# A change to a kernel

A Trainium2 kernel in raw Bass. Each change is traced through the code before it is run; then its result is given, and at the end why.

## The inputs

From the reference program:

~~~python
D_MODEL = 1024
BATCH = 1
SEQ = 256
DEPTH = 2
CHUNK = 64
Q_BLOCK = 128
HEAD_DIM = 64
RMS_EPS = 1e-6
A_HEADS = 4
A_V_DIM = 2 * HEAD_DIM
B_HEADS = 8
IDX_HEADS = 4
IDX_DIM = HEAD_DIM
TOPK_MAX = 256
C_HEADS = D_MODEL // HEAD_DIM
C_LEFT_CHUNKS = 8
C_BAND = (C_LEFT_CHUNKS + 1) * CHUNK
C_REL_CLIP = 128
T5_BUCKETS = 32
T5_MAX_DIST = 1024
T5_HEADS = A_HEADS + B_HEADS
N_GROUPS = 4
EXPERTS_PER_GROUP = 8
N_EXPERTS = N_GROUPS * EXPERTS_PER_GROUP
EXPERT_TOPK = 2
D_EXPERT = D_MODEL // 2
N_EVEN = (DEPTH + 1) // 2
N_ODD = DEPTH // 2
AB_WIDTHS = (A_HEADS * 2 * HEAD_DIM, A_HEADS * 2 * HEAD_DIM, A_HEADS * A_V_DIM,
             B_HEADS * HEAD_DIM, HEAD_DIM, HEAD_DIM, IDX_HEADS * IDX_DIM, IDX_DIM, IDX_HEADS)
AB_SPLITS = tuple(sum(AB_WIDTHS[:i + 1]) for i in range(len(AB_WIDTHS) - 1))
AB_IN = sum(AB_WIDTHS)
AB_OUT = A_HEADS * A_V_DIM + B_HEADS * HEAD_DIM
NEG = -1e30
kernel_name = "hybrid_chunk_causal_diff_dsa_band_hmoe"
def setup_inputs(seed: int = 0) -> dict:
    key = jax.random.key(seed)
    ks = jax.random.split(key, 20)
    f32 = jnp.float32
    def nrm(k, shape, fan_in):
        return jax.random.normal(k, shape, f32) * (fan_in ** -0.5)
    def gain(k, shape):
        return 1.0 + 0.02 * jax.random.normal(k, shape, f32)
    return {
        "x": jax.random.normal(ks[0], (BATCH, SEQ, D_MODEL), f32),
        "t5_bias": 0.2 * jax.random.normal(ks[1], (T5_BUCKETS, T5_HEADS), f32),
        "ln_mix": gain(ks[2], (DEPTH, D_MODEL)),
        "ln_ffn": gain(ks[3], (DEPTH, D_MODEL)),
        "ln_final": gain(ks[4], (D_MODEL,)),
        "ab_w_in": nrm(ks[5], (N_EVEN, D_MODEL, AB_IN), D_MODEL),
        "ab_w_out": nrm(ks[6], (N_EVEN, AB_OUT, D_MODEL), AB_OUT),
        "diff_lambda": 0.1 * jax.random.normal(ks[7], (N_EVEN, 4, HEAD_DIM), f32),
        "diff_subln": gain(ks[8], (N_EVEN, A_V_DIM)),
        "c_w_in": nrm(ks[9], (N_ODD, D_MODEL, 3 * C_HEADS * HEAD_DIM), D_MODEL),
        "c_w_out": nrm(ks[10], (N_ODD, C_HEADS * HEAD_DIM, D_MODEL), C_HEADS * HEAD_DIM),
        "c_rel_bias": 0.2 * jax.random.normal(ks[11], (N_ODD, 2 * C_REL_CLIP + 1, C_HEADS), f32),
        "moe_w_rg": nrm(ks[12], (DEPTH, D_MODEL, N_GROUPS), D_MODEL),
        "moe_b_rg": 0.01 * jax.random.normal(ks[13], (DEPTH, N_GROUPS), f32),
        "moe_w_re": nrm(ks[14], (DEPTH, D_MODEL, N_EXPERTS), D_MODEL),
        "moe_b_re": 0.01 * jax.random.normal(ks[15], (DEPTH, N_EXPERTS), f32),
        "moe_w_gate": nrm(ks[16], (DEPTH, N_EXPERTS, D_MODEL, D_EXPERT), D_MODEL),
        "moe_w_up": nrm(ks[17], (DEPTH, N_EXPERTS, D_MODEL, D_EXPERT), D_MODEL),
        "moe_w_down": nrm(ks[18], (DEPTH, N_EXPERTS, D_EXPERT, D_MODEL), D_EXPERT),
    }
def setup_inputs(seed=0):
    import zlib
    import numpy as np
    out = dict(_drawn_inputs(seed))
    spreads = {}
    factors = {'ln_final': 2.867, 'moe_b_rg': 7.136, 'moe_b_re': 2.922}
    for name, (base, spread) in spreads.items():
        noise = np.random.default_rng([zlib.crc32(name.encode()), seed]).standard_normal(out[name].shape)
        drawn = base * np.exp(spread * noise) if base else spread * noise
        out[name] = __import__('jax').numpy.asarray(drawn.astype(out[name].dtype))
    for name, factor in factors.items():
        out[name] = (out[name] * factor).astype(out[name].dtype)
    return out
~~~

## The kernel

This version passes the check below. Parts that the changes do not touch are left out, as marked.

~~~python
from contextlib import ExitStack
import numpy as np
import concourse.bass as bass
from concourse import mybir
FP32 = mybir.dt.float32
INT32 = mybir.dt.int32
ALU = mybir.AluOpType
ACT = mybir.ActivationFunctionType
AX = mybir.AxisListType
P = 128
SEQ, D, DEPTH = 256, 1024, 2
NT = SEQ // P
NK = D // P
CHUNK = 64
EPS = 1e-6
A_HEADS, B_HEADS, C_HEADS, IDX_HEADS, HD = 4, 8, 16, 4, 64
A_V = 2 * HD
TOPK = SEQ // 4
SCALE = HD ** -0.5
BUCKETS = 32
NEG = -1e30
GONE = -3e38
LAM_INIT = 0.8 - 0.6 * 1.0
GROUPS, PER_GROUP, TOP_EXPERTS = 4, 8, 2
EXPERTS = GROUPS * PER_GROUP
F = D // 2
NF = F // P
ROUTES = GROUPS + EXPERTS
CW = 256
AB_IN = 2500
A_CHUNKS = -(-AB_IN // CW)
C_CHUNKS = 3 * D // CW
IN_CHUNKS = (A_CHUNKS, C_CHUNKS)
IN_WIDTH = (AB_IN, 3 * D)
SLOT_W = NK * CW
OUT_CHUNKS = D * NK // SLOT_W
KPC = NK // OUT_CHUNKS
AT_ONCE = 2
SLOTS = P // AT_ONCE
PAIRS = EXPERTS // AT_ONCE
MAX_PASSES = SEQ // SLOTS
PEELED = 2
LAST = 3
PICKED = SEQ * TOP_EXPERTS
UP_CHUNKS = 4
KPU = NK // UP_CHUNKS
CHUNKS = 2 * UP_CHUNKS + NF
BL = SEQ + P - 1
BW = BL + 1
PICKS = NT * AT_ONCE
UNITS = 16
ATT = 3
FLUSH = 4
PLACES = CHUNKS + OUT_CHUNKS
IN_BIAS = C_HEADS * SEQ // SLOT_W
SPARE = 2
ONCE = 1 + IN_BIAS + 1 + SPARE
ROUND = PLACES // (PLACES - CHUNKS)
KEPT = ROUND - 1
def once(i, c):
    return c - OUT_CHUNKS if i == KEPT and 0 <= c - OUT_CHUNKS < ONCE else None
def place_of(i, c):
    return (i * CHUNKS + c - (ONCE if (i, c) >= (KEPT, OUT_CHUNKS) else 0)) % PLACES
def signal_of(i, c):
    p = place_of(i, c)
    return p if i < 2 else p - p % 2
def loads(layer, i, c):
    p = signal_of(i, c)
    mixer = (p < IN_CHUNKS[layer] and (layer or p > 0)) or p >= CHUNKS
    return mixer + sum(once(*n) is None and signal_of(*n) == p and (n[0] < 2 or place_of(*n) == p) for n in
                       [divmod(m, CHUNKS) for m in range(i * CHUNKS + c + 1)])
def left_at(p):
    return 2 * ROUND * CHUNKS - 1 - max(m for m in range(2 * ROUND * CHUNKS) if place_of(*divmod(m, CHUNKS)) == p)
def used_before(i, c):
    p = place_of(i, c)
    return 1 + max(m for m in range(i * CHUNKS + c) if once(*divmod(m, CHUNKS)) is None and place_of(*divmod(m, CHUNKS)) == p)
def unit_of(layer, u):
    g, qt, j = u // 4, u // 2 % 2, u % 2
    kind = "c" if layer else ("b", "b", "a", "a")[g]
    return kind, 2 * (g if layer else g % 2) + j, qt, P * (qt + 1)
ORDER = ([8, 9, 6, 7, 0, 2, 4, 1, 3, 5], [8, 0, 4, 1, 5, 9, 2, 6, 10, 3, 7, 11])
BY_DVE = ([8, 9, 1, 3], [4, 1, 9, 6, 3, 11])
STEP_AFTER = ([(0, 3), (2, 3), (4, 0), (4, 1), (4, 3), (1, 0), (1, 1), (1, 3), (3, 0), (3, 1), (3, 2), (3, 3),
               (5, 0), (5, 1), (5, 3)],
              [(1, 1), (1, 3), (5, 1), (5, 3), (2, 1), (2, 3), (6, 1), (6, 3), (3, 0), (3, 2), (7, 0), (7, 3),
               (11, 0), (11, 1), (11, 3)])
SPREAD_AFTER = (6, 0)
INDEX_AFTER = {(6, 1): 0, (6, 2): 1, (6, 3): 2, (7, 0): 3}
def events(layer):
    out, step = [], 0
    for pos, c in enumerate(ORDER[layer]):
        for quarter in range(4):
            out.append(("tile", pos, quarter))
            if quarter == 3:
                out.append(("copy", pos, None))
            if layer == 0:
                if (c, quarter) == SPREAD_AFTER:
                    out.append(("spread", None, None))
                if (c, quarter) in INDEX_AFTER:
                    out.append(("index", INDEX_AFTER[c, quarter], None))
            if (c, quarter) in STEP_AFTER[layer]:
                out.append(("step", step, None))
                step += 1
    return out + [("step", n, None) for n in range(step, UNITS + FLUSH)]
OUT_ORDER = ([4, 5, 6, 7, 0, 1, 2, 3], [0, 1, 2, 3, 4, 5, 6, 7])
EARLY = 4
FIRST_BANK = 5
BLANK = 8
KEPT_AT_WORK = 3
OUT_BANK = (6, 7, 4, 5)
GATHER_BANK = ((0, 1, 2, 3), (6, 7, 4, 5))
PER_BANK = 2
AREA = SLOTS * (AT_ONCE + 1)
COPIES = AT_ONCE * NT
FIRST_COPIES = 1 + NK * (COPIES - 1)
Y_BANK = (0, 1, 4, 5)
LAST_ADDED = (0, 2, 1, 3)
H_BANK = (2, 3, Y_BANK[0], Y_BANK[1])
def output_due(n):
    return n >= FLUSH and (n - FLUSH) % 2 == 1
def by_dve(layer, pos):
    return ORDER[layer][pos] in BY_DVE[layer]
def copies(layer, pos):
    return sum(by_dve(layer, n) == by_dve(layer, pos) for n in range(pos + 1))
def build(nc, x, x_and_rows, gain0, t5, ln_mix, ln_ffn, ln_final, ab_in, ab_out, lam, subln, c_in, c_out, rel,
          w_rg, b_rg, w_re, b_re, w_gate, w_up, w_down, consts, hot_t5, hot_rel, out):
    ctx = ExitStack()
    with ctx:
        def sb(name, shape, dt=FP32):
            return ctx.enter_context(nc.sbuf_tensor(name, shape, dt))
        def sem(name):
            return ctx.enter_context(nc.semaphore(name))
        def per_layer(name):
            return [sem(f"{name}{l}") for l in range(DEPTH)]
# ... lines 135 to 137 left out
        acts = sb("acts", [P, 2 * NT * D + 3 * P + SEQ])
        bias = sb("bias", [P, C_HEADS, SEQ])
# ... lines 140 to 144 left out
        drop0 = sb("drop0", [P, P])
        sm = sb("sm", [P, 128])
        more_passes = sb("more_passes", [1, 1], INT32)
        PS = ctx.enter_context(nc.psum_tensor("PS", [P, 8, 512], FP32))
        bounce = nc.dram_tensor("bounce", [DEPTH, C_HEADS, BW], FP32, kind="Internal")
        wo = places[:, CHUNKS:PLACES, :].rearrange("p c (k n) -> p c k n", n=D)
        xn = acts[:, 0:NT * D].rearrange("p (t n) -> p t n", t=NT)
        xT = acts[:, NT * D:2 * NT * D].rearrange("p (k n) -> p k n", k=NK)
# ... lines 153 to 157 left out
        before = kon[:, P:2 * P]
        ones = kon[:, 2 * P:3 * P]
        def at(base, *shape):
            n = int(np.prod(shape))
            ap = mix[:, base:base + n]
            if len(shape) == 2:
                ap = ap.rearrange("p (a b) -> p a b", b=shape[1])
            if len(shape) == 3:
                ap = ap.rearrange("p (a b c) -> p a b c", b=shape[1], c=shape[2])
            return ap
# ... lines 168 to 170 left out
        kqi = at(4096, 4, SEQ)
# ... lines 172 to 177 left out
        first = places[:, IN_CHUNKS[0]:IN_CHUNKS[0] + 2, :].rearrange("p c (k a n) -> p (c k) a n", a=2, n=SEQ)
# ... lines 179 to 197 left out
        late, both, early = (at(5066 + 2 * j, NT) for j in range(3))
# ... lines 199 to 227 left out
        def ffn_gain(l, k):
            return gain_col[:, (DEPTH + l) * NK + k:(DEPTH + l) * NK + k + 1]
        def place(p):
            return places[:, p, :]
        def whole(i, c):
# ... lines 233 to 240 left out
        def slot(i, c, e):
            w = SLOT_W // AT_ONCE
            return at((5120, 1536)[e], w) if once(i, c) == 0 else whole(i, c)[:, e * w:(e + 1) * w]
# ... lines 244 to 248 left out
        s_xud, s_xua, s_xs = sem("x_gained_dve"), sem("x_gained_act"), sem("x_scaled")
        s_dg, s_rb, s_rbs = sem("rstd_diagonal"), sem("rstd_rows"), sem("rstd_rows_sb")
        s_known = sem("counts_copied")
        s_wrg = sem("router_gained")
        s_hturn, s_hgain = sem("h_turned"), sem("h_gained")
        s_gain, s_ss, s_ms, s_rs, s_xn = sem("gain_in"), sem("squares"), sem("mean_sq"), sem("rstd"), sem("normed")
        s_turn, s_td, s_ta = sem("turned"), sem("turned_dve"), sem("turned_act")
        s_place = [[sem(f"loaded{l}_{p}") for p in range(PLACES)] for l in range(DEPTH)]
        s_once = [sem(f"once_{n}") for n in range(ONCE)]
        s_proj, s_pa, s_pd = per_layer("projected"), per_layer("proj_act"), per_layer("proj_dve")
        s_is, s_ir, s_drop = sem("index_scores"), sem("index_relu"), sem("selection")
        s_sc, s_sr, s_lo, s_ex, s_co = sem("scored"), sem("scores_read"), sem("logits"), sem("exped"), sem("combined")
        s_tp, s_pt, s_pv, s_out = sem("p_turned"), sem("pT_ready"), sem("pv_done"), per_layer("out_read")
        s_vb, s_spread, s_twice = sem("values_b_ready"), sem("spread"), sem("keys_twice")
        s_ssa, s_msa, s_rsa = sem("a_squares"), sem("a_mean_sq"), sem("a_rstd")
        s_lexp, s_lred = sem("lambda_exp"), sem("lambda_sums")
        s_sub, s_od = sem("sub_normed"), per_layer("out_projected")
        s_h = sem("residual")
        s_wr, s_br = per_layer("router_in"), sem("router_bias_in")
        s_lg, s_rd, s_re, s_ch, s_rk = (sem("route_logits"), sem("route_diff"), sem("route_exp"), sem("chosen"), sem("ranked"))
# ... lines 269 to 279 left out
        s_dve, s_final = sem("dve_chain"), sem("final_out")
        def raw_rows(l, heads):
            return bass.AP(bounce, l * C_HEADS * BW, [[1, P], [BW, heads], [1, SEQ]])
        block = ctx.enter_context(nc.Block())
        def proj_dst(l, c):
            if l == 0:
                return [qkA[:, 0:2], qkA[:, 2:4], qkA[:, 4:6], qkA[:, 6:8], vA[:, :, 0:CW], vA[:, :, CW:2 * CW],
                        qB[:, 0:2], qB[:, 2:4], kqi[:, 0:2], kqi[:, 2:4]][c]
            return qkC[:, 2 * c:2 * c + 2] if c < 8 else vC[:, :, (c - 8) * CW:(c - 7) * CW]
        @block.sync
        def _(sp):
            def first_loads():
                for j in range(4):
                    ks = slice(2 * j, 2 * j + 2)
                    sp.dma_start(first[:, ks], x_and_rows[:, ks]).then_inc(s_xt[j], 16)
                w_in(0, 1)
                sp.dma_start(kon[:, :], consts).then_inc(s_kon, 16)
                for t in range(NT):
                    sp.dma_start(h[:, t, :], x[0, t * P:(t + 1) * P, :]).then_inc(s_x[t], 16)
                w_in(0, 2)
                w_in(0, 3)
            def w_in(l, pos):
                c = ORDER[l][pos]
                n = min(CW, IN_WIDTH[l] - c * CW)
                dst = place(pos).rearrange("p (k n) -> p k n", n=CW)[:, :, 0:n]
                sp.dma_start(dst, in_v[l][c, :, :, 0:n]).then_inc(s_place[l][pos], 16)
            def first_small():
                sp.dma_start(lamb, lam[0:1].broadcast_to((P, 4, HD))).then_inc(s_lamin, 16)
                sp.dma_start(sublnb, subln[0:1].broadcast_to((P, A_V))).then_inc(s_lamin, 16)
            def router_in(l):
                if l == 0:
                    for k in range(DEPTH):
                        sp.dma_start(br[:, k, 0:GROUPS], b_rg[k:k + 1].broadcast_to((P, GROUPS))).then_inc(s_br, 16)
                        sp.dma_start(br[:, k, GROUPS:ROUTES], b_re[k:k + 1].broadcast_to((P, EXPERTS))).then_inc(s_br, 16)
                sp.dma_start(wr[:, :, 0:GROUPS], w_rg[l].rearrange("(k p) g -> p k g", k=NK)).then_inc(s_wr[l], 16)
                sp.dma_start(wr[:, :, GROUPS:ROUTES], w_re[l].rearrange("(k p) g -> p k g", k=NK)).then_inc(s_wr[l], 16)
            def w_out(l, c):
                sp.dma_start(wo[:, c], out_v[l][c]).then_inc(s_place[l][CHUNKS + c], 16)
            def block_of(c):
                if c < 2 * UP_CHUNKS:
                    return (w_gate, c) if c < UP_CHUNKS else (w_up, c - UP_CHUNKS)
                return w_down, c - 2 * UP_CHUNKS
# ... lines 322 to 331 left out
            def two_chunks(l, pair, i, c):
                src, j = block_of(c)
                p = place_of(i, c)
                dst = places[:, p:p + 2, :].rearrange("p c n -> p (c n)")
                sp.dma_start(dst, src[l, bass.ds(pair, 1), j // 2].rearrange("o p c n -> p (o c n)")).then_inc(s_place[l][p], 16)
            for l in range(DEPTH):
                if l == 0:
# ... lines 339 to 349 left out
                if l:
                    sp.dma_start(bias[:, :, :], raw_rows(1, C_HEADS)).then_inc(s_z[1], 16)
                router_in(l)
                for c in range(OUT_CHUNKS):
# ... lines 354 to 356 left out
                for c in range(CHUNKS):
                    sp.wait_ge(s_proj[l], c + 1 if c < IN_CHUNKS[l] else 1)
                    chunk(l, 0, 0, c)
                for c in range(OUT_CHUNKS + ONCE - SPARE, OUT_CHUNKS + ONCE):
# ... lines 361 to 393 left out
        def _(pool):
            pool.memset(half, -0.5).then_inc(s_half, 1)
            def rstd_of(n, t):
                pool.wait_ge(s_ss, 2 * n + t + 1)
                pool.tensor_scalar(rstd[:, t:t + 1], ss[:, t:t + 1], 1.0 / D, EPS, ALU.mult, ALU.add).then_inc(s_ms, 1)
                pool.wait_ge(s_ms, 2 * n + t + 1)
                pool.tensor_tensor(rstd[:, t:t + 1], rstd[:, t:t + 1], half[:, 0:1], ALU.pow).then_inc(s_rs, 1)
            def carry_waits(site):
                pool.tensor_tensor(spare[:, site:site + 1], half[:, 0:1], half[:, 0:1], ALU.mult)
            pool.wait_ge(s_half, 1)
            for t in range(NT):
                rstd_of(0, t)
            for l in range(DEPTH):
                if l == 0:
                    for n in range(4):
                        cols = slice(2 * n, 2 * n + 2)
                        pool.wait_ge(s_ssa, 3 * n + 3)
                        pool.tensor_scalar(rsa[:, cols], ssa[:, cols], 1.0 / A_V, EPS, ALU.mult, ALU.add).then_inc(s_msa, 1)
                        pool.wait_ge(s_msa, n + 1)
                        pool.tensor_tensor(rsa[:, cols], rsa[:, cols], half[:, 0:2], ALU.pow).then_inc(s_rsa, 1)
                        pool.wait_ge(s_rsa, 2 * n + 1)
                        ya = xn[:, n % 2, CW * (n // 2):CW * (n // 2 + 1)].rearrange("p (a n) -> p a n", n=A_V)
                        pool.tensor_tensor(ya, ya, rsa[:, cols].unsqueeze(2).broadcast_to((P, 2, A_V)), ALU.mult).then_inc(s_rsa, 1)
                        pool.wait_ge(s_rsa, 2 * n + 2)
                        pool.tensor_tensor(ya, ya, sublnb.unsqueeze(1).broadcast_to((P, 2, A_V)), ALU.mult).then_inc(s_sub, 1)
                pool.wait_ge(s_gcol, 16)
                pool.wait_ge(s_wr[l], 32)
                pool.tensor_tensor(wr[:, :, :], wr[:, :, :], gain_col[:, (DEPTH + l) * NK:(DEPTH + l + 1) * NK].unsqueeze(2)
                                   .broadcast_to((P, NK, ROUTES)), ALU.mult).then_inc(s_wrg, 1)
                for t in range(NT):
                    rstd_of(2 * l + 1, t)
# ... lines 425 to 466 left out
            def load_gain():
                act.dma_start(gain, ln_final.rearrange("(a d) -> a d", a=1).broadcast_to((P, D))).then_inc(s_gain, 16)
            def squares(n, t, junk):
                act.activation(junk, h[:, t], ACT.Square, accum_out=ss[:, t:t + 1]).then_inc(s_ss, 1)
            def turn_copy(j, t):
                act.wait_ge(s_turn, 4 * j + 2 * t + 2)
                act.activation(xT[:, 4:8, t * P:(t + 1) * P], PS[:, 2 * t + 1].rearrange("p (k n) -> p k n", k=4), ACT.Copy)\
                    .then_inc(s_ta, 1)
            def exps(l, u):
                act.wait_ge(s_lo, UNITS * l + u + 1)
                n = unit_of(l, u)[3]
                for j in range(2):
                    act.activation(att[:, u % ATT, j, 0:n], att[:, u % ATT, j, 0:n], ACT.Exp, bias=nmax[:, u % ATT, j:j + 1],
                                   accum_out=den[:, 2 * u + j:2 * u + j + 1]).then_inc(s_ex, 1)
            def probs_copy(l, u):
                kind, _, _, n = unit_of(l, u)
                w = n if kind == "a" else 2 * n
                act.wait_ge(s_tp, UNITS * l + u + 1)
                if u >= 2:
                    act.wait_ge(s_pv, UNITS * l + u - 1)
                act.activation(pT[:, u % 2, 0:w], PS[:, 2 + u % 2, 0:w], ACT.Copy).then_inc(s_pt, 1)
            def outputs(l, u):
                kind, i, qt, _ = unit_of(l, u)
                act.wait_ge(s_pv, UNITS * l + u + 1)
                act.activation((qB if kind == "b" else qkC)[:, i, qt * P:(qt + 1) * P], PS[:, 4 + u % 2, 0:P], ACT.Copy)\
                    .then_inc(s_out[l], 1)
# ... lines 493 to 500 left out
            def spread_copy():
                act.wait_ge(s_spread, 1)
                act.activation(vB, PS[:, 5, 0:NT * HD].rearrange("p (t n) -> p t n", t=NT), ACT.Copy).then_inc(s_vb, 1)
                act.activation(wI, PS[:, 5, NT * HD:NT * (HD + IDX_HEADS)].rearrange("p (t n) -> p t n", t=NT), ACT.Copy,
                               scale=(IDX_HEADS ** -0.5) * (HD ** -0.5)).then_inc(s_vb, 1)
# ... lines 506 to 513 left out
            def mixer(l):
                for what, n, _ in events(l):
                    if what == "copy" and l and n == 0:
                        act.wait_ge(s_proj[l], 1)
                        for t in range(NT):
                            act.wait_ge(s_rs, 2 * 2 * l + t + 1)
                            ins = act.activation(vC[:, t, 0:CW], PS[:, 6, t * CW:(t + 1) * CW], ACT.Copy, scale=rstd[:, t:t + 1])
                        ins.then_inc(s_pa[l], 1)
                    elif what == "copy" and not by_dve(l, n):
                        act.wait_ge(s_proj[l], n + 1)
                        act.activation(proj_dst(l, ORDER[l][n]), PS[:, 6 + n % 2].rearrange("p (a n) -> p a n", a=2), ACT.Copy)\
                            .then_inc(s_pa[l], 1)
                    elif what == "spread":
                        spread_copy()
                    elif what == "index":
                        index_relu(n)
                    elif what == "step":
                        if 2 <= n <= UNITS + 1:
                            probs_copy(l, n - 2)
                        if n < UNITS:
                            exps(l, n)
                        if output_due(n) and unit_of(l, n - FLUSH)[0] == "a":
                            outputs_a(n - FLUSH)
                        if n >= FLUSH and unit_of(l, n - FLUSH)[0] != "a":
                            outputs(l, n - FLUSH)
# ... lines 539 to 565 left out
                def counts_copy(t):
                    act.wait_ge(s_rk, 2 * NT * l + 2 * t + 2)
                    act.activation(known[:, t], PS[:, 5, t * P:t * P + 2 * EXPERTS + 1], ACT.Copy).then_inc(s_known, 1)
                def exps_of(t):
                    for j, (a, b) in enumerate(((rd_g, re_g), (rd_e, re_e))):
                        act.wait_ge(s_rd, 2 * NT * l + 2 * t + j + 1)
                        act.activation(b[:, t], a[:, t], ACT.Exp).then_inc(s_re, 1)
# ... lines 573 to 589 left out
                def entry_of(i, e, j):
                    return act.value_load(tables[0:1, j, bass.ds(i * AT_ONCE + e, 1)], min_val=0, max_val=(SEQ, SLOTS, SEQ)[j])
                def entries_of(i, e):
                    return [entry_of(i, e, j) for j in range(3)]
# ... lines 594 to 686 left out
        def _(dve):
            chain = [0]
            def link(ins):
                chain[0] += 1
                ins.then_inc(s_dve, 1)
                dve.wait_ge(s_dve, chain[0])
            def scaled(n, t, cols=slice(0, D)):
                dve.wait_ge(s_rs, 2 * n + t + 1)
                dve.wait_ge(s_gain, 16)
                dve.scalar_tensor_tensor(xn[:, t, cols], h[:, t, cols], rstd[:, t:t + 1], gain[:, cols], ALU.mult, ALU.mult)\
                    .then_inc(s_xn, 1)
            def turn_copy(j, t):
                dve.wait_ge(s_turn, 4 * j + 2 * t + 1)
                dve.tensor_copy(xT[:, 0:4, t * P:(t + 1) * P], PS[:, 2 * t].rearrange("p (k n) -> p k n", k=4)).then_inc(s_td, 1)
            def mask_bias(l, heads):
                dve.wait_ge(s_z[l], 16)
                link(dve.memset(bias[0:CHUNK, 0:heads, 0:CHUNK], NEG))
            def first_of(k, scores, top, out_sel, w):
                link(dve.tensor_scalar(over[:, 0:w], scores, top, 0.0, ALU.is_gt, ALU.add, accum_out=left[:, 0:1]))
                link(dve.tensor_scalar(same[:, 0:w], scores, top, None, ALU.is_equal))
                link(dve.tensor_scalar(left[:, 1:2], left[:, 0:1], -1.0, float(k), ALU.mult, ALU.add))
                link(dve.tensor_tensor_scan(cand[:, 0:w], same[:, 0:w], same[:, 0:w], 0.0, ALU.add, ALU.max))
                link(dve.scalar_tensor_tensor(same[:, 0:w], cand[:, 0:w], left[:, 1:2], same[:, 0:w], ALU.is_le, ALU.mult))
                link(dve.tensor_tensor(out_sel, same[:, 0:w], over[:, 0:w], ALU.add))
# ... lines 711 to 753 left out
                if kind != "a":
                    a = att[:, u % ATT, :, 0:n]
                    dve.tensor_tensor(a, a, rden[:, 2 * u:2 * u + 2].unsqueeze(2).broadcast_to((P, 2, n)), ALU.mult)\
                        .then_inc(s_co, 1)
                    return
                link(dve.tensor_scalar(att[:, u % ATT, 1, 0:n], att[:, u % ATT, 1, 0:n], rden[:, 2 * u + 1:2 * u + 2], nlam,
                                       ALU.mult, ALU.mult))
                dve.scalar_tensor_tensor(att[:, u % ATT, 0, 0:n], att[:, u % ATT, 0, 0:n], rden[:, 2 * u:2 * u + 1],
                                         att[:, u % ATT, 1, 0:n], ALU.mult, ALU.add).then_inc(s_co, 1)
            def mixer(l):
                for what, n, _ in events(l):
                    if what == "copy" and by_dve(l, n):
                        dve.wait_ge(s_proj[l], n + 1)
                        src = PS[:, 6 + n % 2].rearrange("p (a n) -> p a n", a=2) if l or n else PS[:, FIRST_BANK:7, 0:SEQ]
                        if l == 0 and n == 0:
                            dve.wait_ge(s_rbs, 1)
                            dve.tensor_tensor(kqi[:, 0:2], src, rstd_rows.unsqueeze(1).broadcast_to((P, 2, SEQ)), ALU.mult)\
                                .then_inc(s_pd[0], 1)
                            scale_x()
                        elif l == 0 and n == 1:
                            m = AB_IN % P
                            dve.tensor_tensor(kqi[:, 2], src[:, 0], rstd_rows, ALU.mult)
                            dve.tensor_tensor(kqi[0:m, 3], src[0:m, 1], rstd_rows[0:m], ALU.mult).then_inc(s_pd[0], 1)
                            lambdas()
                        else:
                            dve.tensor_copy(proj_dst(l, ORDER[l][n]), src).then_inc(s_pd[l], 1)
                    elif what == "spread":
                        dve.wait_ge(s_spread, 2)
                        dve.tensor_copy(kqi[HD:P, 0:4:3], PS[HD:P, 4].rearrange("p (a n) -> p a n", a=2)).then_inc(s_twice, 1)
                    elif what == "index" and n % 2 == 1:
                        select(n // 2)
                    elif what == "step":
                        if n == 0:
                            mask_bias(l, C_HEADS if l else A_HEADS + B_HEADS)
                        if n < UNITS:
                            logits(l, n)
                        if 1 <= n <= UNITS:
                            combine(l, n - 1)
            def residual(l, q):
                t, n = q // 2, q % 2
                dve.wait_ge(s_od[l], q + 1 if q < 3 else 3 + OUT_CHUNKS)
                dve.tensor_tensor(h[:, t, 512 * n:512 * n + 512], PS[:, OUT_BANK[q]], h[:, t, 512 * n:512 * n + 512], ALU.add)\
                    .then_inc(s_h, 1)
# ... lines 797 to 803 left out
            def ge(a):
                return a.rearrange("p (g e) -> p g e", g=GROUPS)
            def by_expert(t):
                return group[:, t].unsqueeze(2).broadcast_to((P, GROUPS, PER_GROUP))
            def route(l, t):
                def col(a):
                    return a[:, t:t + 1]
# ... lines 811 to 830 left out
                dve.tensor_tensor_scan(chose_before[:, t, EXPERTS + 1:2 * EXPERTS + 1], chose[:, t], chose[:, t], 0.0,
                                       ALU.add, ALU.max).then_inc(s_ch, 1)
                dve.tensor_scalar(rd_g[:, t], lg[:, t, 0:GROUPS], col(gm), None, ALU.subtract).then_inc(s_rd, 1)
                dve.tensor_scalar(rd_e[:, t], es[:, t], t8[:, t, 0:1], None, ALU.subtract).then_inc(s_rd, 1)
            def weights(l, t, known=None):
                def col(a):
                    return a[:, t:t + 1]
# ... lines 838 to 890 left out
            def gathered_copy(l, b):
                dve.wait_ge(s_g, NK * l + NK // PER_BANK + b + 1)
                dve.wait_ge(s_xg[l], 3 * PER_BANK * (b + 1) + 1)
                ks = (DEPTH + l) * NK + b * PER_BANK
                dve.tensor_tensor(sorted_x[1][:, b * 512:(b + 1) * 512].rearrange("p (k n) -> p k n", k=PER_BANK),
                                  PS[:, GATHER_BANK[1][b]].rearrange("p (k n) -> p k n", k=PER_BANK),
                                  gain_col[:, ks:ks + PER_BANK].unsqueeze(2).broadcast_to((P, PER_BANK, SEQ)), ALU.mult).then_inc(s_xd, 1)
            dve.memset(drop0[:, :], 0.0).then_inc(s_blank, 1)
            dve.wait_ge(s_gcol, 16)
            for k in range(0, NK, 2):
# ... lines 901 to 906 left out
            def scale_x():
                dve.wait_ge(s_xua, NK // 2)
                for half in range(2):
                    ks = slice(half * NK // 2, (half + 1) * NK // 2)
                    dve.tensor_tensor(xT[:, ks], x_gained[:, ks], rstd_rows.unsqueeze(1).broadcast_to((P, NK // 2, SEQ)), ALU.mult)\
                        .then_inc(s_xs, 1)
                dve.wait_ge(s_vec, 1)
                dve.tensor_copy(rows_t5, PS[0:A_HEADS + B_HEADS, 4, 0:BW]).then_inc(s_vecsb, 1)
            def lambdas():
                dve.wait_ge(s_lamin, 32)
                for j in range(2):
                    link(dve.tensor_tensor(lamb[:, 2 * j], lamb[:, 2 * j], lamb[:, 2 * j + 1], ALU.mult))
                    dve.tensor_reduce(lsum[:, j:j + 1], lamb[:, 2 * j], AX.X, ALU.add).then_inc(s_lred, 1)
                dve.wait_ge(s_lexp, 1)
                link(dve.tensor_tensor(nlam, lsum[:, 3:4], lsum[:, 2:3], ALU.subtract))
                link(dve.tensor_scalar(nlam, nlam, -LAM_INIT, None, ALU.add))
                link(dve.tensor_scalar(sublnb, sublnb, 1.0 - LAM_INIT, None, ALU.mult))
            for l in range(DEPTH):
                if l:
                    for t in range(NT):
                        dve.wait_ge(s_rs, 2 * 2 * l + t + 1)
                        dve.tensor_scalar(rstd_diag1[:, t], ident, rstd[:, t:t + 1], None, ALU.mult).then_inc(s_dg, 1)
                    dve.wait_ge(s_hgain, 4)
                    dve.wait_ge(s_rb, l + 1)
                    for half in range(2):
                        ks = slice(half * NK // 2, (half + 1) * NK // 2)
                        dve.tensor_tensor(xT[:, ks], x_raw[:, ks], PS[:, Y_BANK[2], 0:SEQ].unsqueeze(1).broadcast_to((P, NK // 2, SEQ)),
                                          ALU.mult).then_inc(s_xs, 1)
                mixer(l)
                if l == 0:
                    for t in range(NT):
                        dve.wait_ge(s_turn, 2 * t + 1)
                        dve.tensor_copy(xT[:, 0:2, t * P:(t + 1) * P], PS[:, 2 * t, 0:2 * P].rearrange("p (k n) -> p k n", k=2))\
                            .then_inc(s_td, 1)
                residual(l, 0)
                residual(l, 1)
                residual(l, 2)
                turn_copy(l + 1, 0)
# ... lines 945 to 979 left out
                def summed(n):
                    q = LAST_ADDED[n]
                    t, cols = q // 2, slice(512 * (q % 2), 512 * (q % 2) + 512)
                    dve.wait_ge(s_sca[l], n + 1)
                    dve.tensor_tensor(h[:, t, cols], PS[:, Y_BANK[q]], h[:, t, cols], ALU.add).then_inc(s_add[l], 1)
                def gained_turn(q):
                    t, b = q // 2, q % 2
                    dve.wait_ge(s_hturn, q + 1)
                    dve.tensor_tensor(x_raw[:, 4 * b:4 * b + 4, t * P:(t + 1) * P], PS[:, H_BANK[q]].rearrange("p (k n) -> p k n", k=4),
                                      gain_col[:, NK + 4 * b:NK + 4 * b + 4].unsqueeze(2).broadcast_to((P, 4, P)), ALU.mult)\
                        .then_inc(s_hgain, 1)
# ... lines 991 to 1005 left out
        def _(pe):
            mm = nc.tensor.matmul
            turns = [0]
            def half_turn(t, b):
                for kk in range(4):
                    last = nc.tensor.transpose(PS[:, 2 * t + b, kk * P:(kk + 1) * P], h[:, t, (4 * b + kk) * P:(4 * b + kk + 1) * P], ident)
                last.then_inc(s_turn, 1)
            def turn(t):
                for b in range(2):
                    half_turn(t, b)
                turns[0] += 1
            def turned(t=1):
                pe.wait_ge(s_td, turns[0] + t - 1)
                pe.wait_ge(s_ta, turns[0] + t - 1)
            def copied(l, c):
                pos = ORDER[l].index(c)
                pe.wait_ge((s_pd if by_dve(l, pos) else s_pa)[l], copies(l, pos))
            def project_tile(l, pos, quarter):
                half, ks = quarter // 2, range(quarter % 2 * NK // 2, (quarter % 2 + 1) * NK // 2)
                c = ORDER[l][pos]
                w = place(pos).rearrange("p (k n) -> p k n", n=CW)
                bank = PS[:, 6 + pos % 2]
                src = x_gained if l == 0 and pos < 2 else x_raw if l and pos == 0 else xT
                if l == 0 and pos == 0:
                    pe.wait_ge(s_xud, quarter + 1)
                    pe.wait_ge(s_xua, quarter + 1)
                    for k in (2 * quarter, 2 * quarter + 1):
                        for part in range(2):
                            last = mm(PS[:, (FIRST_BANK, 6)[part], 0:SEQ], first[:, k, 1, part * P:(part + 1) * P], x_gained[:, k, :],
                                      start=(k == 0), stop=(k == NK - 1))
                    if quarter == 3:
                        last.then_inc(s_proj[0], 1)
                    return
                if pos == 2 - l and quarter < 2:
                    pe.wait_ge(s_xs, 2 * l + quarter + 1)
                if quarter == 0:
                    if l or pos:
                        pe.wait_ge(s_place[l][pos], 16)
                    if pos >= 2:
                        copied(l, ORDER[l][pos - 2])
                if c not in (4, 5) if l == 0 else c < 8:
                    m = min(P, IN_WIDTH[l] - c * CW - half * P)
                    for k in ks:
                        last = mm(bank[0:m, half * SEQ:(half + 1) * SEQ], w[:, k, half * P:half * P + m], src[:, k, :],
                                  start=(k == 0), stop=(k == NK - 1))
                else:
                    for k in ks:
                        last = mm(bank[:, half * CW:(half + 1) * CW], src[:, k, half * P:half * P + P], w[:, k, :],
                                  start=(k == 0), stop=(k == NK - 1))
                if quarter == 3:
                    last.then_inc(s_proj[l], 1)
            def pair_scores(q, kt, qt, n, signal):
                for j in range(2):
                    last = mm(PS[:, j, 0:n], q[HD * j:HD * j + HD, qt * P:(qt + 1) * P],
                              kt[HD * j:HD * j + HD, 0:n], start=True, stop=True)
                last.then_inc(signal, 1)
            def rstd_along(l):
                pe.wait_ge(s_kon, 16)
                for t in range(NT):
                    pe.wait_ge(s_dg, NT * l + t + 1)
                    last = mm(PS[:, Y_BANK[2] if l else 0, t * P:(t + 1) * P], ones, (rstd_diag1 if l else rstd_diag)[:, t], start=True, stop=True)
                last.then_inc(s_rb, 1)
            def turn_h(q):
                t, b = q // 2, q % 2
                pe.wait_ge(s_add[0], LAST_ADDED.index(q) + 1)
                for kk in range(4):
                    last = nc.tensor.transpose(PS[:, H_BANK[q], kk * P:(kk + 1) * P], h[:, t, (4 * b + kk) * P:(4 * b + kk + 1) * P], ident)
                last.then_inc(s_hturn, 1)
            def bias_rows():
                pe.wait_ge(s_tab, 16 * 4)
                mm(PS[0:A_HEADS + B_HEADS, 4, 0:BW], tab5, hot5, start=True, stop=True).then_inc(s_vec, 1)
                for a in range(2):
                    last = mm(PS[0:C_HEADS, 3, 0:BW], tabr[:, a], hotr[:, a], start=(a == 0), stop=(a == 1))
                last.then_inc(s_vec, 1)
# ... lines 1080 to 1090 left out
            def index_scores(v):
                if v:
                    pe.wait_ge(s_ir, v)
                else:
                    pe.wait_ge(s_twice, 1)
                pair_scores(kqi[:, 1 + v % 2], kqi[:, 3], v // 2, P * (v // 2 + 1), s_is)
# ... lines 1097 to 1152 left out
            def out_part(l, q, part, signal=False):
                t, b = q // 2, q % 2
                for m in part:
                    k = m if q == 3 else OUT_ORDER[l][m]
                    if q == 0:
                        pe.wait_ge(s_place[l][CHUNKS + k // KPC], 16)
                    if l:
                        src = qkC[:, k]
                    else:
                        src = qB[:, k - 4] if k >= 4 else xT[:, k]
                    last = mm(PS[:, OUT_BANK[q]], src[:, t * P:(t + 1) * P], wo[:, k // KPC, k % KPC, 512 * b:512 * b + 512],
                              start=(m == 0), stop=(m == NK - 1))
                    if q == 3 and m % KPC == KPC - 1:
                        last.then_inc(s_od[l], 1)
                    elif m == NK - 1:
                        last.then_inc(s_od[l], 1)
            def early_out(l, n):
                q, part = n // 2, range(n % 2 * EARLY // 2, (n % 2 + 1) * EARLY // 2)
                if n == 0:
                    pe.wait_ge(s_out[l], 8)
                if part[0] == 0:
                    copied(l, ORDER[l][q - 2])
                out_part(l, q, part)
            def turn_heads(t):
                for b in range(2):
                    for kk in range(2):
                        k = 2 * b + kk
                        last = nc.tensor.transpose(PS[:, 2 * t + b, kk * P:(kk + 1) * P], xn[:, t, k * P:(k + 1) * P], ident)
                    last.then_inc(s_turn, 1)
                turns[0] += 1
            def mixer(l):
                for what, n, quarter in events(l):
                    if what == "tile":
                        if l and n == 0:
                            pe.wait_ge(s_hgain, quarter + 1)
                        project_tile(l, n, quarter)
                        if l and n == 0 and quarter < 2:
                            turn_h(2 + quarter)
                        if (l, n, quarter) in ((0, 1, 3), (1, 0, 2)):
                            rstd_along(l)
                        if (l, n, quarter) == (0, 1, 3):
                            bias_rows()
                    elif what == "index":
                        index_scores(n)
                    elif what == "spread":
                        spread()
                    elif what == "step":
                        if n < UNITS:
                            scores(l, n)
                        elif n - UNITS < EARLY:
                            early_out(l, n - UNITS)
                        if 2 <= n <= UNITS + 1:
                            turn_probs(l, n - 2)
                        if 3 <= n <= UNITS + 2:
                            values(l, n - 3)
# ... lines 1208 to 1218 left out
            def ranks(l, t):
                pe.wait_ge(s_ch, NT * l + t + 1)
                o = t * P
                mm(PS[:, 4, o:o + EXPERTS], before, chose_before[:, t, 0:EXPERTS], start=True, stop=False)
                mm(PS[:, 4, o:o + EXPERTS], ones, chose_before[:, t, EXPERTS:2 * EXPERTS], start=False, stop=True).then_inc(s_rk, 1)
                if t:
                    pe.wait_ge(s_known, NT * l + t)
                mm(PS[:, 5, o:o + 2 * EXPERTS + 1], ones, chose_before[:, t], start=True, stop=True).then_inc(s_rk, 1)
            def gather(l, t, banks=range(NK // PER_BANK)):
                pe.wait_ge(s_pk, NT * l + t + 1)
# ... lines 1229 to 1238 left out
                def chunk_there(n, c, rounds):
                    if once(n, c) is not None:
                        pe.wait_ge(s_once[once(n, c)], (AT_ONCE if once(n, c) == 0 else 1) * 16 * (l + 1))
                    else:
                        pe.wait_ge(s_place[l][signal_of(n, c)], rounds * (16 * (ROUND * CHUNKS // PLACES)) + 16 * loads(l, n, c))
# ... lines 1244 to 1271 left out
                def scatter(q, first=False, final=False):
                    t, b = q // 2, q % 2
                    last = mm(PS[:, Y_BANK[q]], pickT[:, t], ye[:, 512 * b:512 * b + 512], start=first, stop=final)
                    if final:
                        last.then_inc(s_sca[l], 1)
                def ye_there(i):
                    pe.wait_ge(s_ya[l], i + 1)
                    pe.wait_ge(s_yd[l], i + 1)
                    pe.wait_ge(s_pkT[l], i + 1)
# ... lines 1281 to 1410 left out
_INS = ["x", "x_and_rows", "gain_column", "t5_bias", "ln_mix", "ln_ffn", "ln_final", "ab_w_in", "ab_w_out", "diff_lambda", "diff_subln", "c_w_in",
# ... lines 1412 to 1431 left out
    def mixer_in(w):
        chunks = -(-w.shape[1] // CW)
        padded = np.zeros((D, chunks * CW), w.dtype)
        padded[:, :w.shape[1]] = w
        return padded.reshape(NK, P, chunks, CW).transpose(2, 1, 0, 3)
    def mixer_out(w):
        return w.reshape(OUT_CHUNKS, KPC, P, D).transpose(0, 2, 1, 3)
    def up(w):
        return w.reshape(DEPTH, PAIRS, AT_ONCE, UP_CHUNKS // 2, 2, KPU, P, F).transpose(0, 1, 3, 6, 4, 2, 5, 7) \
            .reshape(DEPTH, PAIRS, UP_CHUNKS // 2, P, 2, SLOT_W)
    def down(w):
        return w.reshape(DEPTH, PAIRS, AT_ONCE, NF // 2, 2, P, D).transpose(0, 1, 3, 5, 4, 2, 6).reshape(DEPTH, PAIRS, NF // 2, P, 2, SLOT_W)
# ... lines 1444 to 1449 left out
def kernel(**inputs):
# ... lines 1451 to 1456 left out
    for name in _INS + ["consts", "hot_t5", "hot_rel"]:
# ... lines 1458 to 1460 left out
        args.append(nc.dram_tensor(f"in_{name}", a.shape, mybir.dt.from_np(a.dtype), kind="ExternalInput").ap())
    args.append(nc.dram_tensor("out_0", (1, SEQ, D), FP32, kind="ExternalOutput").ap())
# ... lines 1463 to 1466 left out
~~~

## The check

Each version is built for the chip and then run in the instruction-level simulator with its race detector on. The run must end, and the outputs must be finite and agree with the reference within bounds. A version can fail by a data race, a semaphore race, a deadlock, NaN or inf, wrong values, a read of memory that it has not written, or a refusal by the build. The simulator fills memory that was never written with NaN and refuses most reads of bytes that still belong to an earlier tile.

## Change 1, to the kernel above

~~~diff
--- before.py
+++ after.py
@@ -86,11 +86,20 @@
                (11, 0), (11, 1), (11, 3)])
 SPREAD_AFTER = (6, 0)
 INDEX_AFTER = {(6, 1): 0, (6, 2): 1, (6, 3): 2, (7, 0): 3}
+WINO_FROM = (len(ORDER[0]), 2)
+def nth(layer, pos):
+    return pos - WINO_FROM[layer] + (len(ORDER[0]) - WINO_FROM[0] if layer else 0)
+def sums_before(layer):
+    return 4 if layer and WINO_FROM[0] < len(ORDER[0]) else 0
+def wino(layer, pos):
+    return pos >= WINO_FROM[layer]
 def events(layer):
     out, step = [], 0
     for pos, c in enumerate(ORDER[layer]):
         for quarter in range(4):
             out.append(("tile", pos, quarter))
+            if quarter == 1 and wino(layer, pos):
+                out.append(("sums", pos, None))
             if quarter == 3:
                 out.append(("copy", pos, None))
             if layer == 0:
@@ -119,7 +128,7 @@
 def output_due(n):
     return n >= FLUSH and (n - FLUSH) % 2 == 1
 def by_dve(layer, pos):
-    return ORDER[layer][pos] in BY_DVE[layer]
+    return wino(layer, pos) or ORDER[layer][pos] in BY_DVE[layer]
 def copies(layer, pos):
     return sum(by_dve(layer, n) == by_dve(layer, pos) for n in range(pos + 1))
 def build(nc, x, x_and_rows, gain0, t5, ln_mix, ln_ffn, ln_final, ab_in, ab_out, lam, subln, c_in, c_out, rel,
@@ -256,6 +265,8 @@
         s_place = [[sem(f"loaded{l}_{p}") for p in range(PLACES)] for l in range(DEPTH)]
         s_once = [sem(f"once_{n}") for n in range(ONCE)]
         s_proj, s_pa, s_pd = per_layer("projected"), per_layer("proj_act"), per_layer("proj_dve")
+        s_xsum, s_tsum, s_raw = sem("token_sums"), sem("weight_sums"), sem("raw_products")
+        s_four, s_read = sem("four_products"), sem("four_read")
         s_is, s_ir, s_drop = sem("index_scores"), sem("index_relu"), sem("selection")
         s_sc, s_sr, s_lo, s_ex, s_co = sem("scored"), sem("scores_read"), sem("logits"), sem("exped"), sem("combined")
         s_tp, s_pt, s_pv, s_out = sem("p_turned"), sem("pT_ready"), sem("pv_done"), per_layer("out_read")
@@ -286,6 +297,25 @@
                 return [qkA[:, 0:2], qkA[:, 2:4], qkA[:, 4:6], qkA[:, 6:8], vA[:, :, 0:CW], vA[:, :, CW:2 * CW],
                         qB[:, 0:2], qB[:, 2:4], kqi[:, 0:2], kqi[:, 2:4]][c]
             return qkC[:, 2 * c:2 * c + 2] if c < 8 else vC[:, :, (c - 8) * CW:(c - 7) * CW]
+        def quarters(l, pos):
+            c = ORDER[l][pos]
+            dst = proj_dst(l, c)
+            if c in (4, 5) if l == 0 else c >= 8:
+                return dst.rearrange("p i (j n) -> p i j n", n=P)
+            return dst.rearrange("p j (i n) -> p i j n", n=P)
+        def first_sum(l, pos):
+            if pos + 2 < len(ORDER[l]):
+                return quarters(l, pos + 2)
+            j = pos + 2 - len(ORDER[l])
+            if l:
+                return quarters(l, (2, 4)[j])
+            return (kqi[:, 1:3], bias[:, 13:16:2])[j].rearrange("p j (i n) -> p i j n", n=P)
+        def tokens(i, j):
+            return xT[:, 4 * j:4 * j + 4, i * P:(i + 1) * P]
+        token_sum = acts[:, 0:NT * D].rearrange("p (s k n) -> p s k n", s=4, k=4)
+        partial = [at(5640, P), drop0[:, :]]
+        def weights_of(pos, i, j):
+            return place(pos).rearrange("p (k n) -> p k n", n=CW)[:, 4 * i:4 * i + 4, j * P:(j + 1) * P]
         @block.sync
         def _(sp):
             def first_loads():
@@ -400,10 +430,27 @@
                 pool.tensor_tensor(rstd[:, t:t + 1], rstd[:, t:t + 1], half[:, 0:1], ALU.pow).then_inc(s_rs, 1)
             def carry_waits(site):
                 pool.tensor_tensor(spare[:, site:site + 1], half[:, 0:1], half[:, 0:1], ALU.mult)
+            def two_by_two(a):
+                return a.rearrange("p (a b) n -> p a b n", b=2)
+            def weight_sums(l):
+                for pos in range(WINO_FROM[l], len(ORDER[l])):
+                    n = nth(l, pos)
+                    b11, b12, b21, b22 = (weights_of(pos, i, j) for i in range(2) for j in range(2))
+                    pool.wait_ge(s_place[l][pos], 16)
+                    pool.tensor_tensor(first_sum(l, pos), two_by_two(b12), two_by_two(b11), ALU.subtract).then_inc(s_tsum, 1)
+                    pool.wait_ge(s_tsum, 4 * n + 1)
+                    pool.tensor_tensor(b12, b22, b12, ALU.subtract).then_inc(s_tsum, 1)
+                    pool.wait_ge(s_raw, 2 * n + 1)
+                    pool.wait_ge(s_tsum, 4 * n + 2)
+                    pool.tensor_tensor(b11, b12, b11, ALU.add).then_inc(s_tsum, 1)
+                    pool.wait_ge(s_raw, 2 * n + 2)
+                    pool.wait_ge(s_tsum, 4 * n + 3)
+                    pool.tensor_tensor(b21, b21, b11, ALU.subtract).then_inc(s_tsum, 1)
             pool.wait_ge(s_half, 1)
             for t in range(NT):
                 rstd_of(0, t)
             for l in range(DEPTH):
+                weight_sums(l)
                 if l == 0:
                     for n in range(4):
                         cols = slice(2 * n, 2 * n + 2)
@@ -760,9 +807,37 @@
                                        ALU.mult, ALU.mult))
                 dve.scalar_tensor_tensor(att[:, u % ATT, 0, 0:n], att[:, u % ATT, 0, 0:n], rden[:, 2 * u:2 * u + 1],
                                          att[:, u % ATT, 1, 0:n], ALU.mult, ALU.add).then_inc(s_co, 1)
+            def token_sums(l):
+                a11, a12, a21, a22 = (tokens(i, j) for i in range(2) for j in range(2))
+                dve.wait_ge(s_xs, 2 * l + 2)
+                dve.tensor_tensor(token_sum[:, 2], a11, a21, ALU.subtract).then_inc(s_xsum, 1)
+                dve.tensor_tensor(token_sum[:, 0], a21, a22, ALU.add).then_inc(s_xsum, 1)
+                dve.wait_ge(s_xsum, sums_before(l) + 2)
+                dve.tensor_tensor(token_sum[:, 1], token_sum[:, 0], a11, ALU.subtract).then_inc(s_xsum, 1)
+                dve.wait_ge(s_xsum, sums_before(l) + 3)
+                dve.tensor_tensor(token_sum[:, 3], a12, token_sum[:, 1], ALU.subtract).then_inc(s_xsum, 1)
+            def four_read(l, pos):
+                n, c = nth(l, pos), quarters(l, pos)
+                p = PS[:, 6].rearrange("p (m n) -> p m n", n=P)
+                dve.wait_ge(s_four, n + 1)
+                if pos > WINO_FROM[l]:
+                    dve.wait_ge(s_pd[l], copies(l, pos - 1))
+                link(dve.tensor_copy(partial[l], p[:, 0]))
+                link(dve.tensor_tensor(c[:, 0], partial[l].unsqueeze(1).broadcast_to((P, 2, P)), p[:, 1:3], ALU.add))
+                dve.tensor_tensor(partial[l], c[:, 0, 1], p[:, 3], ALU.add).then_inc(s_read, 1)
+            def three_read(l, pos):
+                n, c = nth(l, pos), quarters(l, pos)
+                p = PS[:, 7].rearrange("p (m n) -> p m n", n=P)
+                dve.wait_ge(s_proj[l], pos + 1)
+                dve.wait_ge(s_read, n + 1)
+                link(dve.tensor_tensor(c[:, 0, 1], c[:, 0, 1], p[:, 1], ALU.add))
+                dve.tensor_tensor(c[:, 1], partial[l].unsqueeze(1).broadcast_to((P, 2, P)), p[:, 0:2], ALU.add)
+                dve.tensor_tensor(c[:, 0, 1], c[:, 0, 1], p[:, 2], ALU.add).then_inc(s_pd[l], 1)
             def mixer(l):
                 for what, n, _ in events(l):
-                    if what == "copy" and by_dve(l, n):
+                    if what == "copy" and wino(l, n):
+                        three_read(l, n)
+                    elif what == "copy" and by_dve(l, n):
                         dve.wait_ge(s_proj[l], n + 1)
                         src = PS[:, 6 + n % 2].rearrange("p (a n) -> p a n", a=2) if l or n else PS[:, FIRST_BANK:7, 0:SEQ]
                         if l == 0 and n == 0:
@@ -777,6 +852,8 @@
                             lambdas()
                         else:
                             dve.tensor_copy(proj_dst(l, ORDER[l][n]), src).then_inc(s_pd[l], 1)
+                    elif what == "sums":
+                        four_read(l, n)
                     elif what == "spread":
                         dve.wait_ge(s_spread, 2)
                         dve.tensor_copy(kqi[HD:P, 0:4:3], PS[HD:P, 4].rearrange("p (a n) -> p a n", a=2)).then_inc(s_twice, 1)
@@ -932,6 +1009,8 @@
                         ks = slice(half * NK // 2, (half + 1) * NK // 2)
                         dve.tensor_tensor(xT[:, ks], x_raw[:, ks], PS[:, Y_BANK[2], 0:SEQ].unsqueeze(1).broadcast_to((P, NK // 2, SEQ)),
                                           ALU.mult).then_inc(s_xs, 1)
+                    dve.wait_ge(s_proj[l], 1)
+                    token_sums(l)
                 mixer(l)
                 if l == 0:
                     for t in range(NT):
@@ -1020,7 +1099,43 @@
             def copied(l, c):
                 pos = ORDER[l].index(c)
                 pe.wait_ge((s_pd if by_dve(l, pos) else s_pa)[l], copies(l, pos))
+            def seven_products(l, pos, quarter):
+                n, by_column = nth(l, pos), ORDER[l][pos] not in ((4, 5) if l == 0 else (8, 9, 10, 11))
+                def product(bank, m, a, b):
+                    for k in range(4):
+                        held, moved = (b[:, k], a[:, k]) if by_column else (a[:, k], b[:, k])
+                        last = mm(PS[:, bank, m * P:(m + 1) * P], held, moved, start=(k == 0), stop=(k == 3))
+                    return last
+                if quarter == 0:
+                    pe.wait_ge(s_place[l][pos], 16)
+                    if pos == WINO_FROM[l]:
+                        copied(l, ORDER[l][pos - 2])
+                    else:
+                        pe.wait_ge(s_read, n)
+                    product(6, 0, tokens(0, 0), weights_of(pos, 0, 0)).then_inc(s_raw, 1)
+                    product(6, 1, tokens(0, 1), weights_of(pos, 1, 0)).then_inc(s_raw, 1)
+                elif quarter == 1:
+                    pe.wait_ge(s_xsum, sums_before(l) + 3)
+                    pe.wait_ge(s_tsum, 4 * n + 2)
+                    product(6, 3, token_sum[:, 2], weights_of(pos, 0, 1))
+                    pe.wait_ge(s_tsum, 4 * n + 3)
+                    product(6, 2, token_sum[:, 1], weights_of(pos, 0, 0)).then_inc(s_four, 1)
+                elif quarter == 2:
+                    copied(l, ORDER[l][pos - 1])
+                    t1 = first_sum(l, pos)
+                    for k in range(4):
+                        b = t1[:, k // 2, k % 2]
+                        held, moved = (b, token_sum[:, 0, k]) if by_column else (token_sum[:, 0, k], b)
+                        mm(PS[:, 7, P:2 * P], held, moved, start=(k == 0), stop=(k == 3))
+                    pe.wait_ge(s_xsum, sums_before(l) + 4)
+                    product(7, 2, token_sum[:, 3], weights_of(pos, 1, 1))
+                else:
+                    pe.wait_ge(s_tsum, 4 * n + 4)
+                    product(7, 0, tokens(1, 1), weights_of(pos, 1, 0)).then_inc(s_proj[l], 1)
             def project_tile(l, pos, quarter):
+                if wino(l, pos):
+                    seven_products(l, pos, quarter)
+                    return
                 half, ks = quarter // 2, range(quarter % 2 * NK // 2, (quarter % 2 + 1) * NK // 2)
                 c = ORDER[l][pos]
                 w = place(pos).rearrange("p (k n) -> p k n", n=CW)
@@ -1171,7 +1286,7 @@
                 if n == 0:
                     pe.wait_ge(s_out[l], 8)
                 if part[0] == 0:
-                    copied(l, ORDER[l][q - 2])
+                    copied(l, ORDER[l][-1 if wino(l, len(ORDER[l]) - 1) else q - 2])
                 out_part(l, q, part)
             def turn_heads(t):
                 for b in range(2):
~~~

### Trace

1. The diff, hunk by hunk.
 - Constants: `WINO_FROM = (len(ORDER[0]), 2)` = (10, 2); `nth`, `sums_before`, `wino`; `events` gains ("sums", pos) after quarter 1.
 - `by_dve` is true for every layer-1 pos >= 2.
 - Five semaphores: `s_xsum, s_tsum, s_raw, s_four, s_read`.
 - Views: `quarters`, `first_sum`, `tokens`, `token_sum` (acts columns 0..2047, the bytes of `xn`), `partial` (`at(5640,P)`, `drop0`), `weights_of`.
 - Pool: `weight_sums(l)` at the head of each layer.
 - DVE: `token_sums`, `four_read` (bank 6), `three_read` (bank 7), a new `mixer` branch, and a call for l=1 after the `s_xs` writes.
 - PE: `seven_products` replaces layer-1 tiles from pos 2; `early_out` waits on the last chunk.

2. Indices. For l=0, `wino(0,pos)` needs pos >= 10, never true, so layer 0 is unchanged. `nth(1,pos)` = pos-2+0, so 0..9. `sums_before(1)`: 10 < 10 is false, so 0. `s_xsum` targets 3 and 4 in layer 1 match four increments. `weight_sums(0)` has an empty range. `early_out(0)` has `wino(0,9)` false, so the old form.

3. Algebra. C = A·B with 2x2 blocks; A rows are token halves i, k halves j; `tokens(i,j)` matches. B blocks: k half i, column half j. S1=A21+A22, S2=S1-A11, S3=A11-A21, S4=A12-S2; T1=B12-B11, T2=B22-T1, T3=B22-B12, T4=T2-B21. The code: T1 in `first_sum`; b12 becomes T3; b11 = T3+B11 = B22-B12+B11 = T2. b21 = B21-T2 = -T4. Products: bank 6 slot 0 P1=A11B11, slot 1 P2=A12B21, slot 3 S3·T3, slot 2 S2·T2. Bank 7: slot 1 S1·T1, slot 2 S4·B22, slot 0 A22·(-T4).
 - C11=P1+P2. U2=P1+S2T2; U3=U2+S3T3; C12=U2+S1T1+S4B22; C21=U3-A22T4; C22=U3+S1T1.
 - `four_read`: partial=P1; c[:,0,0:2]=P1+(p1,p2) = C11, U2; partial=U2+S3T3=U3. `three_read`: c01+=S1T1; c[:,1]=U3+(p0,p1) = (C21, C22); c01+=S4B22. All correct.

4. Layout. `quarters` dims are p i j n, i token half, j column half. For a column-wise qkC chunk `[P, 2, SEQ]`, the product with held=b, moved=a gives [column, token], and dst p j (i n) is right. For vC `[P,2,CW]`, held=a gives [token, column], right. Only one PSUM tensor is read per instruction: `tensor_copy`, then SBUF `partial` plus PSUM; legal. DVE streams: the out `c[:,0]` has shape (P,2,P), matching.

5. T1 shape: `first_sum` is p i j n of (2,2,128); `two_by_two(b12)` maps k 0..3 to (a,b). PE reads `t1[:, k//2, k%2]` consistently. Destinations: pos+2 < 12 gives `quarters(1,pos+2)`, the output area of a later chunk. Is it free when Pool writes? Pos 2 writes T1 to chunk 9's vC, after waiting only `s_place[1][2]`, `s_proj`-unrelated. Pool reaches `weight_sums(1)` after its layer-0 work; the layer-1 weight load at place 2 is later than use of that place. Whether qkC/vC alias other live storage (lines 179–197 left out) cannot be told from the page.

6. T1 slot reuse. T1 of pos n lies in chunk pos+2's output. `four_read` of pos+2 writes c[:,0] after `s_four` n+3, posted after PE's T1 product of pos (program order; the Trainium skill says MATMULs complete in program order). Closed by `s_four`. And Pool's write of T1 is before PE's read? PE waits `s_tsum >= 4n+2` in quarter 1 before quarter 2. Pool's two ops, T1 then T3: Pool waits `4n+1` before T3, so 4n+2 implies T1 landed. Closed.

7. Last two positions, j=0 and 1: `quarters(1, 2)` and `quarters(1, 4)`. ORDER[1] = [4,0,1? ...]: literally [8,0,4,1,5,9,2,6,10,3,7,11]. `quarters(l,(2,4)[j])` takes pos 2 and pos 4, which are chunks ORDER[1][2]=4 and ORDER[1][4]=5. Those are qkC[:,8:10] and qkC[:,10:12].

8. Question: are chunks 4 and 5 dead when pos 10 and 11 write T1? Chunks 0..3 are the query side (`unit_of` i = 0..7 in qkC, outputs written back into qkC[:, i]), so chunks 4..7 are keys, qkC[:,8+i]. Chunk 4 holds keys for i=0,1 and chunk 5 those for i=2,3. Units for g=0: u=0..3, i=0,1; g=1: u=4..7, i=2,3. Pool's writes at pos 10 (chunk 7) and pos 11 (chunk 11) are gated by `s_place[1][10]` (a DMA loaded early), and Pool's own chain: `s_raw` 2n+2 for pos 9 (n=7) and `s_tsum`.

9. Which score steps precede that? `STEP_AFTER[1]`: (1,1),(1,3) steps 0,1; (5,1),(5,3) steps 2,3; (2,1),(2,3) 4,5; (6,1),(6,3) 6,7; (3,0),(3,2) 8,9; (7,0),(7,3) 10,11; (11,..) 12..14. ORDER positions: 1 at pos 3, 5 at 4, 2 at 6, 6 at 7, 3 at 9, 7 at 10, 11 at 11. Pos 10's T1 is written after Pool finishes pos 9, which waits `s_raw >= 16`, raised by the products of pos 9 quarter 0. PE had issued steps 0..7 by then, so score matmuls for u=0..3 (chunk 4) completed in program order. Closed. Pos 11's T1 into chunk 5 needs scores of u=4..7, steps 4..7, issued by pos 7; Pool waits `s_raw >= 18` from pos 10. Closed. But step 2 uses chunk 4 keys with i=0,1 at steps 0..3, after chunk 1 at pos 3 quarter 1?

10. Correction on the query side: unit 0 (g=0, j=0) is i=0, chunk 0 (pos 1) and chunk 4 (pos 2); u=4 needs chunks 1 and 5, step 4. Step 4 comes at (2,1), pos 6, after chunk 5's copy at pos 4. `scores` is left out, but its `copied` wait is computed from `copies`. New `copies` for layer 1: DVE positions 2..11 plus BY_DVE among 0,1; ORDER[0]=8 and ORDER[1]=0 are not in BY_DVE, so ACT has pos 0,1 and DVE 1..10 for pos 2..11. `s_pd` counts one per `three_read`. Consistent.

11. PE and DVE order. Quarter 0 at pos 2: `copied(1, ORDER[1][0])`, `s_pa` 1, frees bank 6. Later: `s_read >= n`, given by the previous `four_read`. Quarter 2 writes bank 7 after `copied(ORDER[pos-1])`; at pos 2 this is pos 1's ACT copy. `four_read` reads bank 6 after `s_four`, posted by the last matmul of quarter 1. Bank 7 is read after `s_proj`, pos+1: pos 0,1 give 2, pos 2 gives 3. The PSUM groups close one at a time, k=0 starts each; the zero-region clear leaves finished data intact. Closed. The bank-6 reads do not meet PE's bank-7 writes.

12. DVE deadlock? Events put "sums" before any step due after quarter 1 and "copy" before the step after quarter 3. `four_read` waits `s_four`, needing Pool's T2, which needs `s_raw` 2n+1; PE posts that in quarter 0. Pool for pos n+1 needs `s_raw` only. Pool's T4 waits `s_raw` 2n+2. No cycle. PE quarter 0 of pos waits `s_read` n: `four_read(pos-1)`. DVE reaches it past steps for earlier units, whose scores PE has issued. Fine.

13. SBUF hazards in weights: b12 overwritten by T3 while T1 reads it: `4n+1`. b11 overwritten after P1 (`s_raw` 2n+1). b21 after P2 (2n+2). Next use of places: `s_proj[l]` `c+1` for c < 12 before the DMA; all products of pos c are done. Pool's ops on pos are done too, since PE waited `4n+4`. The once/OUT places are outside.

14. `token_sum` bytes overlay `xn`, 2048 floats; xT begins at 2048, disjoint. Previous xn uses in layer 1's start: `x_raw` is written by `gained_turn`. Is `x_raw` the xn area? `project_tile` pos 0 reads x_raw, and `token_sums` waits `s_proj[1] >= 1`, exactly that hazard. DVE reads of x_raw by the xT multiply precede on the same engine; there is also the `s_xs` wait. x_gained's ending is layer 0. The ACT side's pos-0 copy reads PSUM only.

15. `drop0` as `partial[1]`: is the mask needed in layer 1? It is the selection drop for layer-0 index tile 0, memset at start. Layer-1 attention's band masks are in `bias` with `mask_bias`. `logits` is left out; drop0 belongs to kind "b". The new writer is DVE, in program order after its own layer-0 work. PE could read drop0 only in layer 0. Successive DVE ops: `link` after copy; `partial` written by `four_read`'s last op is seen after `s_read`; in `three_read`, c[:,1] and c01 ops touch disjoint bytes. Next `four_read` waits `s_pd`, covering the unlinked c[:,1] read of `partial`? `s_pd` is posted by the third op; the Trainium skill says a next DVE op does not start until the pipe empties, and queues are strict FIFO, so the earlier op has completed reading.

16. Visibility of c[:,1] (second op) to PE through `s_pd` on the third op: FIFO completion on one engine covers it, as layer 0's pair `kqi[:,2]`, `kqi[0:m,3]` does with one increment. The first `token_sum` pair: `s_xsum` 2 counts both. S2 at 3; PE's S3 and S2 reads wait 3; S1 likewise; S4 waits 4.

17. Pool order: is layer-1 Pool blocked earlier, and does layer 1's later Pool work (`s_wr`, `rstd_of(3,t)`) lag? It follows the mixer. Lines 425–466 may contain Pool work for layer 1's start, `rstd_of(2*l+2)`, before the loop turns; that lies before `weight_sums(1)`. Closed for the printed part. `s_tsum` and others have one incrementing engine each, so waits are exact. `early_out(1)` waits on pos 11, `s_pd` 10, before writing OUT_BANK 6 and 7; `s_read` was passed earlier by DVE order. Closed.

18. T1 of early positions: pos 2 into chunk 9 (pos 5? index check: pos+2 is 4). `quarters(1, pos+2)` takes a position, so pos 2 writes chunk 5's qkC[:,10:12], not chunk 9; this corrects step 5. Pool may write it before layer 0's MoE ends if those bytes are shared with expert buffers: place 2's layer-1 load is gated by code that is left out, and `mix` carries the expert areas (`at(5120…)`). Pool joins each MoE by its own lines before; `s_place[1][2]` can rise near the last pair. Pos 3's T1 goes to chunk 9's vC and waits additionally on `s_raw` 2, in the layer-1 mixer. So only pos 2's write is early.

19. Weighing. The arithmetic, PSUM and counts close on the printed lines. The riskiest access is Pool's early first T1 write to qkC[:,10:12], ordered on the printed lines only by `s_place[1][2]` and Pool's program order, with the aliases of that area unprinted. The PE reads of T1 are closed by `s_tsum, 4 * n + 2`. The forecast is a pass, with a data race in that one write as the remaining possibility.

Verdict before the run: it passes the check (chance of passing: 62 in 100).

### Result

The version passed the check.

## Why change 1 passed

A near version was refused by the build:

~~~text
AssertionError: tensor_tensor: in0 and in1 cannot both be in PSUM; an instruction reads at most one non-scalar input from PSUM (copy one to SBUF first)
  line 733, in build: @block.vector
  line 1011, in _: mixer(l)
  line 853, in mixer: four_read(l, n)
  line 823, in four_read: link(dve.tensor_tensor(c[:, 0], p[:, 0:1].broadcast_to((P, 2, P)), p[:, 1:3], ALU.add))
~~~

From that version to this one:

~~~diff
--- before.py
+++ after.py
@@ -821,5 +821,8 @@
                 p = PS[:, 6].rearrange("p (m n) -> p m n", n=P)
                 dve.wait_ge(s_four, n + 1)
-                link(dve.tensor_tensor(c[:, 0], p[:, 0:1].broadcast_to((P, 2, P)), p[:, 1:3], ALU.add))
+                if pos > WINO_FROM[l]:
+                    dve.wait_ge(s_pd[l], copies(l, pos - 1))
+                link(dve.tensor_copy(partial[l], p[:, 0]))
+                link(dve.tensor_tensor(c[:, 0], partial[l].unsqueeze(1).broadcast_to((P, 2, P)), p[:, 1:3], ALU.add))
                 dve.tensor_tensor(partial[l], c[:, 0, 1], p[:, 3], ALU.add).then_inc(s_read, 1)
             def three_read(l, pos):
~~~

The easiest place to break is `four_read`. U2 = P1 + S2·T2 and C11 = P1 + P2 all lie in bank 6, so the first sum invites an add of two PSUM operands. The near version did that: `tensor_tensor(c[:, 0], p[:, 0:1].broadcast_to((P, 2, P)), p[:, 1:3], ALU.add)`, and the build named exactly that line.

The rule comes from the message, which says an instruction reads at most one non-scalar input from PSUM. The Trainium skill's PSUM page agrees, adding that the chip reads a second one as zeros and reports no error.

Here `link(dve.tensor_copy(partial[l], p[:, 0]))` moves P1 to SBUF first, and the add takes `partial[l]` with `p[:, 1:3]`. The remaining sums already pair one SBUF operand with one PSUM operand.

The copy overwrites `partial[l]` earlier in each chunk. The earlier `three_read` reads it in an unlinked add, so `dve.wait_ge(s_pd[l], copies(l, pos - 1))` orders the two. The near run stopped at the build, so what that wait prevents was not run.

Elsewhere T1 sits in a later chunk's output until PE has read it: `s_tsum, 4 * n + 2` precedes the read and `s_four` precedes the overwrite. The last two T1s reuse keys of chunks 4 and 5, whose scores PE has finished before `s_raw` reaches 16 and 18.

The trace in hindsight. Step 4 decided the case the near version failed: "tensor_copy, then SBUF `partial` plus PSUM; legal". Steps 3, 6, 9 and 11 close the algebra, T1 and the banks.

Step 5 is false: "pos 2 writes T1 to chunk 9's vC". Position 4 holds chunk 5, so T1 goes to `qkC[:, 10:12]`; step 18 corrects it. Step 12's "needs `s_raw` only" is too narrow, because Pool also waits on `s_place[l][pos]` and on its own `s_tsum`; neither closes a cycle. Step 14's "reads PSUM only" misses `scale=rstd[:, t:t + 1]`, which that ACT copy reads from SBUF.

Step 15 leans on "does not start until the pipe empties", but the VectorE page adds that an op not held starts earlier; the `s_pd` wait is what closes that reuse.

Steps 9, 10, 14, 15, 17 and 18 lean partly on left-out lines: `scores`, the definition of `x_raw`, the readers of `drop0`, Pool's earlier work and the buffer aliases. The clean run settles step 19's open race on the early T1 write for the simulator only.

To carry over. When a rewrite makes VectorE add partial products from one PSUM bank, check that each instruction takes at most one PSUM tensor, and that any SBUF scratch introduced for it is not overwritten before its previous reader is waited for.
